# A change to a kernel

A Trainium2 kernel in raw Bass. Each change is traced through the code before it is run; then its result is given, and at the end why.

## The inputs

From the reference program:

~~~python
D_MODEL = 1024
BATCH = 1
SEQ = 256
DEPTH = 1
PLE_DIM = 256
GMLP_WIDTH = 1024
GMLP_GROUPS = 8
GMLP_CHUNK = 128
MOBA_HEADS = 8
MOBA_HEAD_DIM = 128
MOBA_WIDTH = MOBA_HEADS * MOBA_HEAD_DIM
MOBA_BLOCK = 256
MOBA_TOPK = 3
MOBA_QCHUNK = 32
REL_BUCKETS = 32
REL_MAX_DISTANCE = 1024
PEER_HEADS = 8
PEER_N_KEYS = 128
PEER_N_EXPERTS = PEER_N_KEYS * PEER_N_KEYS
PEER_TOPK = 16
PEER_KEY_DIM = 256
PEER_KEY_HALF = PEER_KEY_DIM // 2
PEER_TOK_CHUNK = 128
IN_WIDTHS = (GMLP_WIDTH, GMLP_WIDTH, MOBA_WIDTH, MOBA_WIDTH, MOBA_WIDTH, D_MODEL, D_MODEL)
IN_TOTAL = sum(IN_WIDTHS)
LN_EPS = 1e-5
NEG_INF = -1e30
_first_inputs = first_inputs
_narrow_inputs = first_inputs
DEPTH_2 = 2
N_MIXERS = 3
HEAD_DIM = 64
N_HEADS = D_MODEL // HEAD_DIM
D_FF = 4 * D_MODEL
ROPE_THETA = 10000.0
NORM_EPS = 1e-6
NEG_INF_2 = -1e30
NSA_KV_GROUPS = 4
NSA_CMP_LEN = 32
NSA_CMP_STRIDE = 16
NSA_CMP_HIDDEN = 4 * HEAD_DIM
NSA_SEL_LEN = 64
NSA_TOP_N = 16
NSA_WINDOW = 512
NSA_SEL_QBLOCK = 32
def setup_inputs(seed=0):
    out = dict(first_inputs(seed))
    for name, value in second_inputs(seed + 1).items():
        if name != "x":
            out[name + "_2"] = value
    for name, value in third_inputs(seed + 2).items():
        if name != "x":
            out[name + "_3"] = value
    return out
def setup_inputs(seed=0):
    import zlib
    import numpy as np
    out = dict(_drawn_inputs(seed))
    spreads = {}
    factors = {'norm_g_2': 8.0,
     'nsa_cmp_pos_2': 6.475,
     'fox_b_f_2': 3.433,
     'c_3': 3.462,
     'ada_w_3': 3.309,
     'ada_b_3': 8.0,
     'norm1_w_3': 8.0,
     'norm2_w_3': 8.0,
     'final_norm_w_3': 7.536,
     'm_w_in_3': 7.485,
     'm_i_bias_3': 24.396,
     'm_f_bias_3': 8.0,
     'm_conv_w_3': 8.0,
     'm_conv_b_3': 64.0,
     'm_norm_w_3': 8.0,
     'm_w_out_3': 7.55,
     'h_w_in_3': 6.355,
     'h_norm_w_3': 64.0,
     'h_w_out_3': 6.298,
     'ffn_w_gate_3': 6.019,
     'ffn_w_up_3': 5.619,
     'ffn_w_down_3': 5.657,
     'moe_router_3': 8.0,
     'moe_w_gate_3': 8.0,
     'moe_w_up_3': 7.524,
     'moe_w_down_3': 7.494}
    for name, (base, spread) in spreads.items():
        noise = np.random.default_rng([zlib.crc32(name.encode()), seed]).standard_normal(out[name].shape)
        drawn = base * np.exp(spread * noise) if base else spread * noise
        out[name] = jnp.asarray(drawn.astype(out[name].dtype))
    for name, factor in factors.items():
        out[name] = (out[name] * factor).astype(out[name].dtype)
    return out
~~~

## The kernel

This version passes the check below. Parts that the changes do not touch are left out, as marked.

~~~python
import math
from contextlib import ExitStack, contextmanager
import concourse.bass as bass
import numpy as np
from concourse import mybir
F32 = mybir.dt.float32
F32R = mybir.dt.float32r
BF16 = mybir.dt.bfloat16
U32 = mybir.dt.uint32
ALU = mybir.AluOpType
ACT = mybir.ActivationFunctionType
AX = mybir.AxisListType
P = 128
TOKENS = 256
TT = TOKENS // P
D = 1024
DK = D // P
CHUNK = 4096
RING = 4
WIDE = 512
# ... lines 21 to 25 left out
HEADS_A, HEADS_B, HEADS_C = 8, 16, 8
KEYS, TOPK, PEER_HEADS = 128, 16, 8
GROUPS, REP, HD = 4, 4, 64
# ... lines 29 to 31 left out
SLOTS = EXPERTS + EXTRA
# ... lines 33 to 90 left out
    rows = [_k_major(a["ada_w_3"][layer][:, n:n + WIDE]) for layer in range(2) for n in range(0, 6 * D, WIDE)]
# ... lines 92 to 148 left out
    bias = np.concatenate([toeplitz[:, :P, :P], toeplitz[:, P:, :]], 2).transpose(1, 0, 2).reshape(P, -1)
# ... lines 150 to 195 left out
    def __init__(self, eng, sem):
        self.eng, self.sem, self.n = eng, sem, 0
# ... lines 198 to 202 left out
    def __init__(self, dram, widths, ring, loaded, used, row_used):
        self.dram, self.widths, self.ring, self.loaded, self.used, self.row_used = dram, widths, ring, loaded, used, row_used
        self.rows = []
        self.asked = 0
        self.taken = 0
        self.pending = False
        self.early = []
# ... lines 210 to 246 left out
    def wait(self, eng, c, turn=None):
# ... lines 248 to 254 left out
class Parts:
    SLOTS = 4
    def __init__(self, stream, kinds, hi, lo, high_ready, split, block_used):
        self.stream, self.hi, self.lo = stream, hi, lo
        self.high_ready, self.split, self.block_used = high_ready, split, block_used
        self.blocks = [(stream.taken + n, kind, q) for n, kind in enumerate(kinds) if kind != "." for q in range(4)]
        self.n_high = self.n_low = self.n_used = 0
# ... lines 262 to 287 left out
        c, _, q = self.blocks[b]
# ... lines 289 to 302 left out
def build(nc, d, widths, offsets):
    ctx = ExitStack()
    with ctx:
# ... lines 306 to 309 left out
        def sbuf(name, shape, dt=F32, mem=ctx):
            return mem.enter_context(buffer(name, shape, dt))
# ... lines 312 to 314 left out
        def signals(*names):
            stage[0] += 1
            sems = [nc.alloc_semaphore(f"{n}_{stage[0]}") for n in names]
            if former:
                nc.clear_and_free_semaphores(former)
            former[:] = sems
            yield sems
# ... lines 322 to 326 left out
        ident = sbuf("ident", [P, P])
        ones = sbuf("ones", [P, TOKENS])
        mask = sbuf("mask", [P, TRI])
        eps_ln = sbuf("eps_ln", [P, 1])
        eps_rms = sbuf("eps_rms", [P, 1])
# ... lines 332 to 334 left out
        ps = ctx.enter_context(nc.psum_tensor("ps", [P, 8, WIDE], F32))
        loaded = [ctx.enter_context(nc.semaphore(f"chunk_loaded_{i}")) for i in range(RING)]
        quarter_loaded = [ctx.enter_context(nc.semaphore(f"quarter_loaded_{i}")) for i in range(3)]
        used = ctx.enter_context(nc.semaphore("chunk_used"))
        row_used = ctx.enter_context(nc.semaphore("row_used"))
# ... lines 340 to 343 left out
        def col(name, n=0, rows=P):
            o = offsets["cols"][name][0] + n
            return cols[0:rows, o:o + 1]
# ... lines 347 to 350 left out
        def product_t(pe, rhs, blocks, at, ready, freed, banks=4):
# ... lines 352 to 365 left out
        def product_n(pe, lhsT, at, ready, freed, tiles=TT, k_tiles=DK):
# ... lines 367 to 380 left out
        PARTS = ("high_ready", "split", "block_used")
# ... lines 382 to 391 left out
        def parts_t(pe, weights, x_parts, at, ready, freed, x_ready=None):
# ... lines 393 to 409 left out
        def parts_n(pe, weights, x_parts, at, ready, freed, x_ready=None, halfway=None):
# ... lines 411 to 434 left out
        def keep_warm(pe, n, bank):
            columns = ones[:].bitcast(BF16)
            for _ in range(n):
                pe.matmul(ps[:, bank, :], columns[:, 0:P], columns, start=True, stop=True, skip_group_check=True)
        def transposes(pe, src, ready, freed, blocks=DK, banks=4, first=0):
            for b in range(blocks):
# ... lines 441 to 444 left out
                last.then_inc(ready, 1)
# ... lines 446 to 448 left out
# ... lines 449 to 454 stand in the diff
        rstd = sbuf("rstd", [P, TT])
# ... lines 456 to 464 left out
        def invert(dve, root, rooted, t, inverted):
            dve.wait_ge(rooted, t + 1)
            dve.reciprocal(rstd[:, t:t + 1], root[:, t:t + 1]).then_inc(inverted, 1)
            dve.wait_ge(inverted, t + 1)
        def mean_square(act, out, of, to):
            return act.activation(out, of, ACT.Square, scale=D ** -0.5, accum_out=to)
        def square_x(act, x_ready, junk, t, x_squared):
# ... lines 472 to 478 stand in the diff
                act.activation(junk(t), halves(x[:, t, :]), ACT.Square, bias=less_mean[:, t:t + 1],
                               accum_out=squares[:, t, 0:1]).then_inc(squared, 1)
                act.wait_ge(squared, t + 1)
                act.activation(y_root[:, t:t + 1], squares[:, t, 0:1], ACT.Sqrt, scale=1.0 / D, bias=eps_ln[:]).then_inc(rooted, 1)
# ... lines 483 to 490 left out
        def layer_norm(dve, step, y, g, b, out, var_ready, rstd_ready, between=lambda n: None):
# ... lines 492 to 505 left out
            for t in range(TT):
# ... lines 507 to 537 stand in the diff
                    if self.whole:
                        act.activation(hT[:, b, :], self.turned_block(b), ACT.Identity, scale=self.gain(b),
                                       bias=self.bias(b)).then_inc(self.turned_read, 1)
            def split(self, dve):
                for b in range(DK):
                    if not self.whole:
                        dve.wait_ge(self.act_hi, b + 1)
                        dve.scalar_tensor_tensor(self.parts[1][:, b, :], self.turned_block(b), self.gain(b), self.parts[0][:, b, :],
                                                 ALU.mult, ALU.subtract).then_inc(self.ready, 1)
                        continue
                    dve.wait_ge(self.turned_read, b + 1)
                    if b % 2:
                        split_block(dve, hT, self.parts, b, self.part_hi, self.ready, b // 2)
                    else:
                        dve.wait_ge(self.act_hi, b // 2 + 1)
                        dve.tensor_tensor(self.parts[1][:, b, :], hT[:, b, :], self.parts[0][:, b, :],
                                          ALU.subtract).then_inc(self.ready, 1)
# ... lines 555 to 819 left out
            def __init__(self, parts):
                self.parts = parts
            def begin(self, sems, mem):
                self.high_ready, self.ready = sems
            def turn(self, pe):
                pe.wait_ge(self.ready, 4)
# ... lines 826 to 835 left out
            def __init__(self, n, scores, logits, values, out, fresh, gate=None):
                self.n, self.scores, self.logits, self.values, self.out = n, scores, logits, values, out
                self.fresh, self.gate = fresh, gate
                self.part = (slice(0, P), slice(P, TRI))
# ... lines 840 to 953 left out
        def feed_forward(kind, tiles, act_func, x_parts, gates=1, starts=True, stops=True, scale_by=None, work=None,
# ... lines 955 to 966 left out
            with signals("up_ready", "acted", "scaled_ready", "full_ready", "high_ready", "hidden_ready", "down_done",
# ... lines 968 to 976 left out
                if work is None:
# ... lines 978 to 984 stand in the diff
# ... lines 985 to 1015 left out
                def _(pe):
# ... lines 1017 to 1061 left out
                    def step(j, i=None):
                        up(j + 1, i)
                        down(j, i)
# ... lines 1065 to 1071 stand in the diff
                    run(pe, step, tiles - 1)
# ... lines 1073 to 1110 left out
                def _(dve):
# ... lines 1112 to 1151 left out
                    def row_part(r, k):
# ... lines 1153 to 1159 left out
                            return
# ... lines 1161 to 1168 stand in the diff
                    split_up(1)
# ... lines 1170 to 1176 left out
        def peer(mem):
# ... lines 1178 to 1478 left out
            with ExitStack() as dense:
# ... lines 1480 to 1488 left out
# ... lines 1489 to 1498 stand in the diff
                        sp.dma_start(mod[g * BAND + ADA_ROWS:(g + 1) * BAND, :],
                                     d["ada"][g * BIAS_ROWS:(g + 1) * BIAS_ROWS, :]).then_inc(bias_loaded, 16)
                    sp.wait_ge(bias_loaded, 16 * (ADA_ROWS // BIAS_ROWS))
# ... lines 1502 to 1507 stand in the diff
                    for t in range(TT):
                        o = halves(x[:, t, :])
# ... lines 1510 to 1520 stand in the diff
# ... lines 1521 to 1640 left out
        def early_down(acted_of, gates, work):
            full = work[:, 1]
            first = stream.taken
            with signals("full_ready", "high_ready", "hidden_ready", "down_done", "down_hi_ready", "down_split") as (
# ... lines 1645 to 1661 left out
                    def load(group):
                        act.wait_ge(full_ready, GROUP * (group + 1))
                        if group == 0:
                            for stored in gates_stored:
                                act.wait_ge(stored, 16 * (TOKENS // SPAN // 2))
                        load_gates(act, gates, group % (KEPT // GROUP), group)
# ... lines 1668 to 1677 left out
                    def scale(j):
                        tokens = lambda ap: ap.rearrange("p (b m) -> p b m", m=SPAN)
                        group = j // GROUP
                        slot = group % (KEPT // GROUP)
                        if j % GROUP == 0 and j >= KEPT:
                            dve.wait_ge(gates_loaded[slot], 16 * (group // (KEPT // GROUP)))
                        dve.tensor_tensor(tokens(full[:, j % 2, :]), tokens(acted_of(j)), gates[:, slot, :, j % GROUP, :],
                                          ALU.mult).then_inc(full_ready, 1)
# ... lines 1686 to 1695 left out
                def _(pe):
                    keep_warm(pe, 7, 0)
                    for j in range(EARLY):
# ... lines 1699 to 1701 left out
                        for t in range(TT):
# ... lines 1703 to 1714 left out
                            for c in range(2):
                                o = c * WIDE
                                last = pe.matmul(ps[:, 4 + 2 * t + c, :], hidden_lo[:, j % 2, tokens], hi[:, o:o + WIDE], start=False,
                                                 stop=False, skip_group_check=True)
                        last.then_inc(down_done, 1)
# ... lines 1720 to 1729 stand in the diff
                else:
                    weighed_y = sbuf("weighed_y", [P, TT, D], mem=own)[:]
                    junk = sbuf("junk", [P, TT, D], mem=own)[:]
                if mixer is not None:
                    weights = weight_parts("nn", sems[:len(PARTS)], own)
                    own_sems = sems[len(PARTS):]
                    mixer.begin(own_sems[:len(mixer.SIGNALS)], own)
# ... lines 1737 to 1742 stand in the diff
# ... lines 1743 to 1745 left out
                    def _(pe):
                        attend.products(pe, attend.fill)
                        mixer.turn(pe)
# ... lines 1749 to 1762 stand in the diff
# ... lines 1763 to 1765 left out
                        act.wait_ge(y_weighed, 1)
# ... lines 1767 to 1771 left out
                    for t in range(TT):
# ... lines 1773 to 1778 left out
                        else:
                            mean_square(act, halves(junk[:, t, :]), y_banks(t), squares[:, t, 0:1]).then_inc(squared, 1)
                            act.wait_ge(squared, t + 1)
                            last = act.activation(y_root[:, t:t + 1], squares[:, t, 0:1], ACT.Sqrt, bias=eps_rms[:])
                        last.then_inc(rooted, 1)
# ... lines 1784 to 1790 stand in the diff
# ... lines 1791 to 1801 left out
                    for t in (1, 0):
# ... lines 1803 to 1808 left out
                        last.then_inc(y_weighed, 1)
                    dve.wait_ge(y_weighed, first_weighed + TT)
                    for t in range(TT):
# ... lines 1812 to 1817 stand in the diff
                        beside.gains(pool)
        def nsa(mem):
            buf, p = params("nsa", mem)
            x_parts = token_parts(mem)
            with ExitStack() as mix:
# ... lines 1823 to 1835 left out
                with signals("params_loaded", "t_ready", "t_read", "n_ready", "n_read", "pool_step", "rot_made", "rotated", "with_sin",
                             "with_cos", "paired", "pairs_copied", *PARTS, *PreNorm.SIGNALS) as (
                        params_loaded, t_ready, t_read, n_ready, n_read, pool_step, rot_made, rotated, with_sin,
                        with_cos, paired, pairs_copied, *sems), ExitStack() as own:
# ... lines 1840 to 1846 stand in the diff
                        sp.dma_start(buf[:], d["nsa"]).then_inc(params_loaded, 16)
                        stream.feed(sp, 6)
# ... lines 1849 to 1855 stand in the diff
# ... lines 1856 to 1886 left out
                    def _(act):
# ... lines 1888 to 1896 left out
                        for a in range(2):
# ... lines 1898 to 1901 left out
# ... lines 1902 to 1908 stand in the diff
# ... lines 1909 to 2123 left out
                attend = Attention(16, scores, logits, lambda i, g, s: v_tok[:, s, of(i)[2], 2 * of(i)[0] + g, :], out,
# ... lines 2125 to 2131 stand in the diff
            x_parts = token_parts(mem)
            with ExitStack() as mix:
# ... lines 2134 to 2142 left out
                with signals("params_loaded", "t_ready", "t_read", "n_ready", "n_read", "act_step", "dve_step", "summed",
                             "turned", "decay_copied", "repeated", "repeated_read", "pool_step", "pick_ready", "parted", *PARTS, *PreNorm.SIGNALS) as (
# ... lines 2145 to 2151 stand in the diff
                    @block.sync
                    def _(sp):
                        sp.dma_start(buf[:], d["fox"]).then_inc(params_loaded, 16)
                        sp.dma_start(buf_end[:], d["end"]).then_inc(params_loaded, 16)
                        stream.feed(sp, 7)
# ... lines 2157 to 2163 stand in the diff
                            at = parts_t(pe, weights, x_parts, at, t_ready, t_read)
# ... lines 2165 to 2192 left out
                    def _(act):
# ... lines 2194 to 2196 left out
                        for at in range(n_t):
# ... lines 2198 to 2207 left out
                            if at == 7:
# ... lines 2209 to 2211 left out
                                act.activation(forget[:, 1], forget[:, 1], ACT.Ln, bias=1.0).then_inc(act_step, 1)
                        weights.high(act, 23)
                        act.wait_ge(turned, 1)
                        act.activation(decay[:], ps[:, 3, 0:TT * HEADS_B].rearrange("p (t h) -> p t h", t=TT),
                                       ACT.Copy).then_inc(decay_copied, 1)
# ... lines 2217 to 2223 stand in the diff
                        weights.low(dve, 7)
# ... lines 2225 to 2267 left out
                attend = Attention(HEADS_B // 2, scores, logits, lambda i, a, s: v[:, s, (2 * i + a) * HD:(2 * i + a) * HD + HD],
                                   lambda i, a: ps[a * HD:a * HD + HD, 4 + i // 2, i % 2 * TOKENS:i % 2 * TOKENS + TOKENS],
# ... lines 2270 to 2280 stand in the diff
                    gated_y = mixer.squares
                else:
# ... lines 2283 to 2293 stand in the diff
                        stream.feed(sp, 2)
                    @block.tensor
                    def _(pe):
                        keep_warm(pe, 22, 0)
                        mixer.turn(pe)
# ... lines 2299 to 2304 stand in the diff
                        mixer.square(act)
# ... lines 2306 to 2309 left out
                        for c in range(2):
                            o = slice(c * WIDE, c * WIDE + WIDE)
                            for t in range(TT):
                                act.wait_ge(x_ready, 1 if c == 0 else 2 + t)
# ... lines 2314 to 2320 stand in the diff
                        return
# ... lines 2322 to 2328 stand in the diff
                        mixer.operands(dve, weights)
                        o = slice(0, WIDE)
                        dve.wait_ge(n_ready, 1)
                        dve.tensor_tensor(gated_y[:, :, o], bank_n(0), spread(gate[:, o], 1, TT), ALU.mult).then_inc(y_gated, 1)
                        dve.wait_ge(y_gated, 1)
                        dve.tensor_tensor(x[:, :, o], x[:, :, o], gated_y[:, :, o], ALU.add).then_inc(x_ready, 1)
                        o = slice(WIDE, D)
                        dve.wait_ge(n_ready, 2)
                        for t in range(TT):
# ... lines 2338 to 2348 stand in the diff
                        sp.dma_start(*ahead).then_inc(ahead_loaded, 16)
                        sp.wait_ge(ahead_loaded, 16)
        class GateRows:
            SIGNALS = ("repeated", "repeated_read")
            def __init__(self, layer, gates):
                self.rows = [layer * 12 + piece * 2 + half for piece in (2, 5) for half in range(2)]
                self.gates = [gate[:, half * WIDE:half * WIDE + WIDE] for gate in gates for half in range(2)]
# ... lines 2356 to 2369 left out
            def __init__(self, shifts, gates, gain):
                super().__init__(0, gates)
                self.shifts, self.gain = shifts, gain
# ... lines 2373 to 2399 left out
            def __init__(self, o, gate, first_w, parts):
                self.o, self.gate, self.first_w, self.parts = o, gate, first_w, parts
# ... lines 2402 to 2444 left out
            def turn(self, pe):
                for b in range(DK):
                    if b >= 4:
                        pe.wait_ge(self.ready, b - 3)
                        keep_warm(pe, 3, b % 4)
                    pe.wait_ge(self.normed, b + 1)
                    for t in range(TT):
                        last = pe.transpose(ps[:, b % 4, t * P:t * P + P], self.o[:, t, b * P:b * P + P], ident[:])
                    last.then_inc(self.turned, 1)
        def mlstm(mem, x_parts, normalise):
# ... lines 2455 to 2464 left out
            with ExitStack() as conv, signals(
# ... lines 2466 to 2470 left out
                    act_step, summed, turned, pool_step, pick_ready, repeated, repeated_read,
# ... lines 2472 to 2478 stand in the diff
# ... lines 2479 to 2491 left out
                def _(sp):
# ... lines 2493 to 2499 stand in the diff
# ... lines 2500 to 2552 left out
                def _(act):
# ... lines 2554 to 2595 left out
                    for p in range(n_pairs):
# ... lines 2597 to 2605 left out
                        if p < TT:
                            act.wait_ge(n_read, 4)
                            act.activation(out_gate[:, p, :], out_gate[:, p, :], ACT.Sigmoid)
                            if p == TT - 1:
                                act.activation(root_of_one[:], ones[:, 0:1], ACT.Sqrt)
# ... lines 2611 to 2617 stand in the diff
# ... lines 2618 to 2687 left out
        def hgrn2(mem, normalise):
# ... lines 2689 to 2725 left out
            with own, signals("t_ready", "t_read", "n_ready", "n_read", "g_copied", "act_step", "dve_step", "diff_ready", "exped",
                              "scaled", "scored", "kept", "placed", "pool_step", "zeroed", "masks_ready", "blocked", "own_keys", "woven", *PARTS, *PreNorm.SIGNALS) as (
# ... lines 2728 to 2734 stand in the diff
                @block.sync
                def _(sp):
# ... lines 2737 to 2743 stand in the diff
# ... lines 2744 to 2777 left out
# ... lines 2778 to 2784 stand in the diff
# ... lines 2785 to 2971 left out
        def mixture(normalise, scratch):
            with signals("logits_ready", "nat_ready", "nat_high", "nat_split", "shares_ready", "exped", "assigned_ready", "ranked",
# ... lines 2974 to 3019 left out
# ... lines 3020 to 3027 stand in the diff
# ... lines 3028 to 3050 left out
                def _(sp):
# ... lines 3052 to 3061 stand in the diff
                    sp.wait_ge(picked_ready, 1)
                    for e in range(EXTRA):
# ... lines 3064 to 3066 left out
                        for f in range(EXPERT_TILES):
                            g = fixed + e * EXPERT_TILES + f
                            sp.wait_ge(down_split, g - 4)
# ... lines 3070 to 3076 stand in the diff
                        for k in range(DK):
# ... lines 3078 to 3188 left out
                def _(dve):
# ... lines 3190 to 3192 left out
                        dve.tensor_tensor(up_part(up_lo, g, half), raw_up(g, half), up_part(up_hi, g, half), ALU.subtract).then_inc(up_split, 1)
# ... lines 3194 to 3200 stand in the diff
                    dve.wait_ge(logits_ready, 1)
# ... lines 3202 to 3369 left out
        def second_and_third(mem):
# ... lines 3371 to 3374 left out
            gain = sbuf("gain", [P, 4, DK], mem=mem)
            held = [mem.enter_context(ExitStack()) for _ in range(4)]
# ... lines 3377 to 3385 stand in the diff
# ... lines 3386 to 3443 left out
~~~

## The check

Each version is built for the chip and then run in the instruction-level simulator with its race detector on. The run must end, and the outputs must be finite and agree with the reference within bounds. A version can fail by a data race, a semaphore race, a deadlock, NaN or inf, wrong values, a read of memory that it has not written, or a refusal by the build. The simulator fills memory that was never written with NaN and refuses most reads of bytes that still belong to an earlier tile.

## Change 1, to the kernel above

~~~diff
--- before.py
+++ after.py
@@ -449,6 +449,7 @@
         x_squares = sbuf("x_squares", [P, TT, 2])
         row_sum = sbuf("row_sum", [P, TT, 2])
         less_mean = sbuf("less_mean", [P, TT])
+        x_rstd = less_mean
         root_of_one = sbuf("root_of_one", [P, 1])
         spare = sbuf("spare", [P, TT])
         x_root, y_root, first_half = moments[:, :, 0], moments[:, :, 1], spare
@@ -472,7 +473,7 @@
             act.wait_ge(x_ready, t + 1)
             mean_square(act, junk[:, t, :], x[:, t, :], x_squares[:, t, 0:1]).then_inc(x_squared, 1)
             act.wait_ge(x_squared, t + 1)
-            act.activation(x_root[:, t:t + 1], x_squares[:, t, 0:1], ACT.Sqrt, bias=eps_rms[:])
+            return act.activation(x_root[:, t:t + 1], x_squares[:, t, 0:1], ACT.Sqrt, bias=eps_rms[:])
         def center(act, mean_ready, junk, squared, rooted):
             for t in range(TT):
                 act.wait_ge(mean_ready, t + 1)
@@ -507,31 +508,38 @@
                 last = dve.scalar_tensor_tensor(out[:, t, :], y[:, t, :], rstd[:, t:t + 1], b, ALU.mult, ALU.add)
                 between(2 + t)
             return last
+        class Turn:
+            SIGNALS = ("x_rooted", "x_inverted", "x_scaled")
+            def __init__(self, sems, xhat):
+                self.rooted, self.inverted, self.scaled = sems
+                self.xhat = xhat
+            def scale(self, dve):
+                for t in range(TT):
+                    dve.wait_ge(self.rooted, t + 1)
+                    dve.reciprocal(x_rstd[:, t:t + 1], x_root[:, t:t + 1]).then_inc(self.inverted, 1)
+                    dve.wait_ge(self.inverted, t + 1)
+                    for o in (slice(0, WIDE), slice(WIDE, D)):
+                        dve.tensor_scalar(self.xhat[:, t, o], x[:, t, o], x_rstd[:, t:t + 1], None, ALU.mult).then_inc(self.scaled, 1)
+            def turn(self, pe):
+                for t in range(TT):
+                    for b in range(DK):
+                        if b % 4 == 0:
+                            pe.wait_ge(self.scaled, 2 * t + b // 4 + 1)
+                        pe.transpose(ps[:, b, t * P:t * P + P], self.xhat[:, t, b * P:b * P + P], ident[:])
         class PreNorm:
-            SIGNALS = ("x_inverted", "x_scaled", "x_turned", "x_turned_read", "x_act_hi", "x_part_hi", "x_part_ready")
-            def __init__(self, gain, x_parts, sems, mem, bias=None, xhat=None, whole=True):
+            SIGNALS = ("x_turned_read", "x_act_hi", "x_part_hi", "x_part_ready")
+            def __init__(self, gain, x_parts, sems, bias=None, whole=True):
                 self.gain, self.parts, self.whole = gain, x_parts, whole
                 self.bias = (lambda b: 0.0) if bias is None else bias
-                self.inverted, self.scaled, self.turned, self.turned_read, self.act_hi, self.part_hi, self.ready = sems
-                self.xhat = sbuf("xhat", [P, TT, D], mem=mem) if xhat is None else xhat
+                self.turned_read, self.act_hi, self.part_hi, self.ready = sems
             def turned_block(self, b):
                 return ps[:, b, 0:TOKENS]
-            def scale(self, dve):
-                dve.reciprocal(rstd[:], x_root[:]).then_inc(self.inverted, 1)
-                dve.wait_ge(self.inverted, 1)
-                for t in range(TT):
-                    dve.tensor_scalar(self.xhat[:, t, :], x[:, t, :], rstd[:, t:t + 1], None, ALU.mult).then_inc(self.scaled, 1)
-            def turn(self, pe):
-                keep_warm(pe, 7, 0)
-                for t in range(TT):
-                    pe.wait_ge(self.scaled, t + 1)
-                    for b in range(DK):
-                        last = pe.transpose(self.turned_block(b)[:, t * P:t * P + P], self.xhat[:, t, b * P:b * P + P], ident[:])
-                        if t == TT - 1:
-                            last.then_inc(self.turned, 1)
+            def lead(self, pe):
+                columns = ones[:].bitcast(BF16)
+                for _ in range(12):
+                    pe.matmul(ps[:, 7, TOKENS:], columns[:, 0:P], columns[:, 0:TOKENS], start=True, stop=True, skip_group_check=True)
             def columns(self, act):
                 for b in range(DK):
-                    act.wait_ge(self.turned, b + 1)
                     if self.parts is not None and (not self.whole or b % 2 == 0):
                         act.activation(self.parts[0][:, b, :], self.turned_block(b), ACT.Identity, scale=self.gain(b),
                                        bias=self.bias(b)).then_inc(self.act_hi, 1)
@@ -978,7 +986,7 @@
                     work = sbuf("work", [P, 2, 2, TOKENS], mem=mem)
                 act_out, full = work[:, 0], work[:, 1]
                 sums = full if gates == 1 else sbuf("sums", [P, 2, 2, TOKENS], mem=mem)
-                norm = None if normalise is None else normalise(norm_sems, mem)
+                norm = None if normalise is None else normalise(norm_sems)
                 block = mem.enter_context(nc.Block())
                 def later(value, i):
                     return value if i is None else i * turn + value
@@ -1065,7 +1073,7 @@
                         if i is None and rows_until(j):
                             sum_rows(rows_until(j))
                     if norm is not None:
-                        norm.turn(pe)
+                        norm.lead(pe)
                     else:
                         keep_warm(pe, 8, 3)
                     up(0)
@@ -1161,8 +1169,6 @@
                         dve.wait_ge(row_step, (DK - 1) * r + k)
                         ins = dve.scalar_tensor_tensor(to, w, rows[0](k), to, ALU.mult, ALU.add)
                         ins.then_inc(row_step if k < DK - 1 else stream.row_used, 1)
-                    if norm is not None:
-                        norm.scale(dve)
                     split_up(0)
                     if norm is not None:
                         norm.split(dve)
@@ -1489,10 +1495,12 @@
                 row_sums = sbuf("row_sums", [P, 4, WIDE], mem=dense)
                 feed_forward("peer", KEYS - EARLY, ACT.Gelu, x_parts, scale_by=gates, starts=False, work=work, ahead=(buf_2[:], d["ln2"]),
                              rows=(lambda k: cond_at[:, k, BAND - 1:BAND], one_at, row_sums))
-            with signals("bias_loaded", "mean_ready", "squared", "rooted", "inverted", "weighed", "normed", "x_squared", "dve_step") as (
-                    bias_loaded, mean_ready, squared, rooted, inverted, weighed, normed, x_squared, dve_step), \
+            with signals("bias_loaded", "mean_ready", "squared", "rooted", "inverted", "weighed", "normed", "x_squared", "dve_step",
+                         *Turn.SIGNALS) as (
+                    bias_loaded, mean_ready, squared, rooted, inverted, weighed, normed, x_squared, dve_step, *turn_sems), \
                     buffer("junk", [P, TT, D]) as junk, nc.Block() as block:
                 z = hT[:].rearrange("p k n -> p (k n)").rearrange("p (t n) -> p t n", t=TT)
+                turn = Turn(turn_sems, z)
                 @block.sync
                 def _(sp):
                     for g in range(ADA_ROWS // BIAS_ROWS):
@@ -1502,6 +1510,7 @@
                 @block.tensor
                 def _(pe):
                     keep_warm(pe, 40, 0)
+                    turn.turn(pe)
                 @block.vector
                 def _(dve):
                     step = Chain(dve, dve_step)
@@ -1510,11 +1519,12 @@
                         step(dve.scalar_tensor_tensor(o, o, 1.0, y_banks(t), ALU.mult, ALU.add, accum_out=row_sum[:, t, 0:1]))
                         dve.tensor_scalar(less_mean[:, t:t + 1], row_sum[:, t, 0:1], -1.0 / D, None, ALU.mult).then_inc(mean_ready, 1)
                     norm_rows(dve, z, p["g"], p["b"], mean_ready, rooted, inverted, weighed, normed)
+                    turn.scale(dve)
                 @block.scalar
                 def _(act):
                     center(act, mean_ready, lambda t: halves(junk[:, t, :]), squared, rooted)
                     for t in range(TT):
-                        square_x(act, normed, junk, t, x_squared)
+                        square_x(act, normed, junk, t, x_squared).then_inc(turn.rooted, 1)
         def load_gates(act, gates, slot, group):
             src = kept_gates.rearrange("b p (g n) -> b p g n", n=GROUP * SPAN)
             src = src[:, :, group, :] if type(group) is int else src[:, :, bass.ds(group, 1), :].rearrange("b p a n -> b p (a n)")
@@ -1720,10 +1730,11 @@
                     stream.taken += EARLY // 4
                     stream.pending = False
         def post_norm(g, mixer=None, beside=None, attend=None, scratch=None):
-            with signals("n_ready", "n_read", "squared", "rooted", "inverted", "y_weighed", "x_ready", "x_squared", *PARTS,
-                         *(mixer.SIGNALS if mixer else ()), *(beside.SIGNALS if beside else ()),
+            with signals("n_ready", "n_read", "squared", "rooted", "inverted", "y_weighed", "x_ready", "x_squared",
+                         *Turn.SIGNALS, *PARTS, *(mixer.SIGNALS if mixer else ()), *(beside.SIGNALS if beside else ()),
                          *(attend.SIGNALS if attend else ())) as (
-                    n_ready, n_read, squared, rooted, inverted, y_weighed, x_ready, x_squared, *sems), ExitStack() as own:
+                    n_ready, n_read, squared, rooted, inverted, y_weighed, x_ready, x_squared, x_rooted, x_inverted, x_scaled,
+                    *sems), ExitStack() as own:
                 first_weighed = 0 if mixer is None else 1
                 if scratch is not None:
                     weighed_y, junk = (scratch[:, n * TT * D:(n + 1) * TT * D].rearrange("p (t n) -> p t n", t=TT) for n in range(2))
@@ -1737,6 +1748,7 @@
                     attend.begin(own_sems[len(mixer.SIGNALS):], own)
                 if beside is not None:
                     beside.begin(sems[len(PARTS):])
+                turn = Turn((x_rooted, x_inverted, x_scaled), weighed_y)
                 block = own.enter_context(nc.Block())
                 if mixer is not None:
                     @block.sync
@@ -1749,14 +1761,17 @@
                         for at in range(2):
                             parts_n(pe, weights, mixer.parts, at, n_ready, n_read, mixer.ready)
                         keep_warm(pe, 24, 0)
+                        turn.turn(pe)
                 else:
                     @block.tensor
                     def _(pe):
                         if beside is not None:
                             beside.select(pe)
-                            keep_warm(pe, 14, 0)
+                            pe.wait_ge(beside.repeated_read, len(beside.rows))
+                            keep_warm(pe, 5, 0)
                         else:
                             keep_warm(pe, 27, 0)
+                        turn.turn(pe)
                 @block.scalar
                 def _(act):
                     if mixer is not None:
@@ -1784,7 +1799,7 @@
                     for t in range(TT):
                         if beside is not None:
                             beside.keep(act, t)
-                        square_x(act, x_ready, junk, t, x_squared)
+                        square_x(act, x_ready, junk, t, x_squared).then_inc(turn.rooted, 1)
                 @block.vector
                 def _(dve):
                     if mixer is not None:
@@ -1812,6 +1827,7 @@
                         invert(dve, y_root, rooted, t, inverted)
                         dve.scalar_tensor_tensor(x[:, t, :], weighed_y[:, t, :], rstd[:, t:t + 1], x[:, t, :], ALU.mult,
                                                  ALU.add).then_inc(x_ready, 1)
+                    turn.scale(dve)
                 if beside is not None:
                     @block.gpsimd
                     def _(pool):
@@ -1840,7 +1856,7 @@
                     pairs = n_rope // 2
                     part_sin = sbuf("part_sin", [P, 2, 2, TOKENS], mem=own)
                     weights = weight_parts("ttttn.", sems[:len(PARTS)], own)
-                    norm = PreNorm(lambda b: col("norm_g", b), x_parts, sems[len(PARTS):], own)
+                    norm = PreNorm(lambda b: col("norm_g", b), x_parts, sems[len(PARTS):])
                     block = own.enter_context(nc.Block())
                     @block.sync
                     def _(sp):
@@ -1849,7 +1865,7 @@
                         sp.wait_ge(params_loaded, 16)
                     @block.tensor
                     def _(pe):
-                        norm.turn(pe)
+                        norm.lead(pe)
                         def rotate(n):
                             pe.wait_ge(t_read, 2 * n + 2)
                             if n >= 2:
@@ -1902,7 +1918,6 @@
                             last.then_inc(pairs_copied, 1)
                     @block.vector
                     def _(dve):
-                        norm.scale(dve)
                         weights.low(dve, 1)
                         norm.split(dve)
                         def sin(n):
@@ -2125,7 +2140,7 @@
                                    lambda i, g: False, gate)
                 post_norm(p["post1"], mixer=HeadsT(x_parts), attend=attend)
             feed_forward("relu2", MLP_TILES, ACT.Relu, x_parts,
-                         normalise=lambda *place: PreNorm(lambda b: col("norm_g", DK + b), x_parts, *place, whole=False))
+                         normalise=lambda norm_sems: PreNorm(lambda b: col("norm_g", DK + b), x_parts, norm_sems, whole=False))
             post_norm(p["post2"])
         def fox(mem, buf_end):
             buf, p = params("fox", mem)
@@ -2145,7 +2160,7 @@
                         params_loaded, t_ready, t_read, n_ready, n_read, act_step, dve_step, summed, turned, decay_copied, repeated,
                         repeated_read, pool_step, pick_ready, parted, *sems), ExitStack() as own:
                     weights = weight_parts("t.tttnn", sems[:len(PARTS)], own)
-                    norm = PreNorm(lambda b: col("norm_g", 2 * DK + b), x_parts, sems[len(PARTS):], own, xhat=v)
+                    norm = PreNorm(lambda b: col("norm_g", 2 * DK + b), x_parts, sems[len(PARTS):])
                     n_t = 4 * 4 + 1
                     pairs = HEADS_B // 2
                     block = own.enter_context(nc.Block())
@@ -2157,7 +2172,7 @@
                         sp.wait_ge(params_loaded, 32)
                     @block.tensor
                     def _(pe):
-                        norm.turn(pe)
+                        norm.lead(pe)
                         at = parts_t(pe, weights, x_parts, 0, t_ready, t_read, norm.ready)
                         at = product_t(pe, hT, [(0, HEADS_B)], at, t_ready, t_read)
                         for _ in range(3):
@@ -2217,7 +2232,6 @@
                         weights.high(act, 24)
                     @block.vector
                     def _(dve):
-                        norm.scale(dve)
                         weights.low(dve, 1)
                         norm.split(dve)
                         step = Chain(dve, dve_step)
@@ -2270,11 +2284,11 @@
                                    lambda i, a: i % 2 == 0)
                 post_norm(p["post1"], mixer=HeadsT(x_parts), attend=attend, scratch=key_bias[:].rearrange("p h n -> p (h n)"))
             feed_forward("relu2", MLP_TILES, ACT.Relu, x_parts,
-                         normalise=lambda *place: PreNorm(lambda b: col("norm_g", 3 * DK + b), x_parts, *place, whole=False))
+                         normalise=lambda norm_sems: PreNorm(lambda b: col("norm_g", 3 * DK + b), x_parts, norm_sems, whole=False))
         def add_gated(gate, mixer=None, beside=None, ahead=None):
-            with signals("n_ready", "n_read", "y_gated", "x_ready", "x_squared", "ahead_loaded", *PARTS, *(mixer.SIGNALS if mixer else ()),
-                         *(beside.SIGNALS if beside else ())) as (
-                    n_ready, n_read, y_gated, x_ready, x_squared, ahead_loaded, *sems), ExitStack() as own:
+            with signals("n_ready", "n_read", "y_gated", "x_ready", "x_squared", "ahead_loaded", *Turn.SIGNALS, *PARTS,
+                         *(mixer.SIGNALS if mixer else ()), *(beside.SIGNALS if beside else ())) as (
+                    n_ready, n_read, y_gated, x_ready, x_squared, ahead_loaded, x_rooted, x_inverted, x_scaled, *sems), ExitStack() as own:
                 if mixer is not None:
                     weights = weight_parts("nn", sems[:len(PARTS)], own)
                     mixer.begin(sems[len(PARTS):], own)
@@ -2283,11 +2297,14 @@
                     gated_y = sbuf("gated_y", [P, TT, D], mem=own)
                 if beside is not None:
                     beside.begin(sems[len(PARTS):])
+                turn = Turn((x_rooted, x_inverted, x_scaled), gated_y)
                 block = own.enter_context(nc.Block())
                 if beside is not None:
                     @block.tensor
                     def _(pe):
                         beside.select(pe)
+                        pe.wait_ge(beside.repeated_read, len(beside.rows))
+                        turn.turn(pe)
                 if mixer is not None:
                     @block.sync
                     def _(sp):
@@ -2299,6 +2316,7 @@
                         for at in range(2):
                             parts_n(pe, weights, mixer.parts, at, n_ready, n_read, mixer.ready)
                         keep_warm(pe, 14, 0)
+                        turn.turn(pe)
                 @block.scalar
                 def _(act):
                     if mixer is not None:
@@ -2314,7 +2332,8 @@
                                 mean_square(act, gated_y[:, t, o], x[:, t, o], x_squares[:, t, c:c + 1]).then_inc(x_squared, 1)
                                 if c == 1:
                                     act.wait_ge(x_squared, TT + 2 + t)
-                                    act.activation(x_root[:, t:t + 1], x_squares[:, t, 1:2], ACT.Sqrt, bias=first_half[:, t:t + 1])
+                                    act.activation(x_root[:, t:t + 1], x_squares[:, t, 1:2], ACT.Sqrt,
+                                                   bias=first_half[:, t:t + 1]).then_inc(turn.rooted, 1)
                             if c == 0:
                                 act.wait_ge(x_squared, TT)
                                 act.activation(first_half[:], x_squares[:, :, 0], ACT.Identity, bias=eps_rms[:]).then_inc(x_squared, 1)
@@ -2322,7 +2341,7 @@
                     for t in range(TT):
                         if beside is not None:
                             beside.keep(act, t)
-                        square_x(act, x_ready, gated_y, t, x_squared)
+                        square_x(act, x_ready, gated_y, t, x_squared).then_inc(turn.rooted, 1)
                 @block.vector
                 def _(dve):
                     if mixer is not None:
@@ -2338,11 +2357,14 @@
                             dve.tensor_tensor(gated_y[:, t, o], bank_n(1)[:, t, :], gate[:, o], ALU.mult).then_inc(y_gated, 1)
                             dve.wait_ge(y_gated, t + 2)
                             dve.tensor_tensor(x[:, t, o], x[:, t, o], gated_y[:, t, o], ALU.add).then_inc(x_ready, 1)
+                        turn.scale(dve)
                         return
                     for t in range(TT):
                         dve.tensor_tensor(halves(gated_y[:, t, :]), y_banks(t), halves(gate), ALU.mult).then_inc(y_gated, 1)
                         dve.wait_ge(y_gated, t + 1)
                         dve.tensor_tensor(x[:, t, :], x[:, t, :], gated_y[:, t, :], ALU.add).then_inc(x_ready, 1)
+                    if ahead is None:
+                        turn.scale(dve)
                 if ahead is not None:
                     @block.sync
                     def _(sp):
@@ -2472,7 +2494,7 @@
                     qk_ready, biased, exped, scored, multiplied, divided, near_ready, far_ready, probs_turned, turned_copied,
                     weighted, parted, *sems):
                 weights = weight_parts("t.tnnnn", sems[:len(PARTS)], conv)
-                norm = normalise(x_parts, sems[len(PARTS):], conv, out_gate)
+                norm = normalise(x_parts, sems[len(PARTS):])
                 raw = sbuf("raw", [P, DK, before + TOKENS], mem=conv)
                 hT_flat = hT[:].rearrange("p k n -> p (k n)")
                 raw_flat = raw[:].rearrange("p k n -> p (k n)")
@@ -2493,7 +2515,7 @@
                     stream.feed(sp, 7)
                 @block.tensor
                 def _(pe):
-                    norm.turn(pe)
+                    norm.lead(pe)
                     at = parts_t(pe, weights, x_parts, 0, t_ready, t_read, norm.ready)
                     at = product_t(pe, hT, [(0, HEADS_C), (HEADS_C, HEADS_C)], at, t_ready, t_read)
                     at = parts_t(pe, weights, x_parts, at, t_ready, t_read)
@@ -2611,7 +2633,6 @@
                 @block.vector
                 def _(dve):
                     step = Chain(dve, dve_step)
-                    norm.scale(dve)
                     weights.low(dve, 1)
                     norm.split(dve)
                     dve.memset(raw[:, :, 0:before], 0.0).then_inc(pad_ready, 1)
@@ -2728,7 +2749,7 @@
                     t_ready, t_read, n_ready, n_read, g_copied, act_step, dve_step, diff_ready, exped,
                     scaled, scored, kept, placed, pool_step, zeroed, masks_ready, blocked, own_keys, woven, *sems):
                 weights = weight_parts("ttttnnnn", sems[:len(PARTS)], own)
-                norm = normalise(x_parts, sems[len(PARTS):], own, out_gate)
+                norm = normalise(x_parts, sems[len(PARTS):])
                 log_f = cum
                 soft = hT
                 block = own.enter_context(nc.Block())
@@ -2737,7 +2758,7 @@
                     stream.feed(sp, 8)
                 @block.tensor
                 def _(pe):
-                    norm.turn(pe)
+                    norm.lead(pe)
                     at = 0
                     for _ in range(4):
                         at = parts_t(pe, weights, x_parts, at, t_ready, t_read, norm.ready if at == 0 else None)
@@ -2778,7 +2799,6 @@
                 @block.vector
                 def _(dve):
                     step = Chain(dve, dve_step)
-                    norm.scale(dve)
                     weights.low(dve, 1)
                     norm.split(dve)
                     weights.low(dve, 23)
@@ -3020,8 +3040,7 @@
                 act_out = hT[:, 0, :].rearrange("p (a n) -> p a n", a=2)
                 hid = hT[:, 1, :].rearrange("p (a n) -> p a n", a=2)
                 flat = ring[:].rearrange("p a n -> p (a n)")
-                xhat = flat[:, RING * CHUNK - TT * D:].rearrange("p (t n) -> p t n", t=TT)
-                norm = normalise(norm_sems, own, xhat)
+                norm = normalise(norm_sems)
                 block = own.enter_context(nc.Block())
                 tiles = SLOTS * EXPERT_TILES
                 fixed = EXPERTS * EXPERT_TILES
@@ -3052,10 +3071,8 @@
                     def load(g, src):
                         sp.dma_start(chunk(g), src).then_inc(chunk_loaded[g % 5], 16)
                     sp.dma_start(buf[:], d["router"]).then_inc(router_loaded, 16)
-                    for g in range(4):
+                    for g in range(5):
                         load(g, d["experts"][g])
-                    sp.wait_ge(norm.turned, DK)
-                    load(4, d["experts"][4])
                     for g in range(5, fixed):
                         sp.wait_ge(down_split, g - 4)
                         load(g, d["experts"][g])
@@ -3070,7 +3087,7 @@
                             load(g, d["experts"][bass.ds(at + f, 1)].rearrange("a p n -> (a p) n"))
                 @block.tensor
                 def _(pe):
-                    norm.turn(pe)
+                    norm.lead(pe)
                     pe.wait_ge(norm.turned_read, DK)
                     pe.wait_ge(router_loaded, 16)
                     for t in range(TT):
@@ -3194,7 +3211,6 @@
                     def seats(slots):
                         return dve.tensor_tensor(seat[:, :, slots, :], spread(spread(position, 1, slots.stop - slots.start), 1, TT),
                                                  spread(place[:, :, slots], 3, P), ALU.is_equal)
-                    norm.scale(dve)
                     dve.tensor_copy(unit[:], ident[:]).then_inc(unit_made, 1)
                     for half in range(2):
                         up_low(0, half)
@@ -3377,9 +3393,9 @@
             gates = [sbuf("ada_gate", [P, D], mem=held[n]) for n in range(4)][::-1]
             held.reverse()
             post_norm(p_end["post2"], beside=Modulation(shifts, gates[0:2], gain))
-            def norm(n, x_parts, sems, mem, xhat=None):
-                return PreNorm(lambda b: gain[:, n, b:b + 1], x_parts, sems, mem,
-                               lambda b: shifts[:, n, b // 4, b % 4:b % 4 + 1], xhat)
+            def norm(n, x_parts, sems):
+                return PreNorm(lambda b: gain[:, n, b:b + 1], x_parts, sems,
+                               lambda b: shifts[:, n, b // 4, b % 4:b % 4 + 1])
             def gate(n):
                 return gates[n][:]
             with ExitStack() as own:
~~~

### Trace

**Step 1. The hunks in order.**
- `x_rstd = less_mean`: alias, [P, 2].
- `square_x` returns its Sqrt instruction.
- New class `Turn` with semaphores `x_rooted`, `x_inverted`, `x_scaled`. `scale` writes `x_rstd` and `xhat`. `turn` writes `ps[:, b, 0:256]`, banks 0..7.
- `PreNorm` loses `scale`, `turn`, `xhat` and `x_turned`. It gains `lead`, 12 matmuls into `ps[:, 7, 256:512]`. `columns` loses `act.wait_ge(self.turned, b + 1)`.
- `feed_forward`, `nsa`, `fox`, `mlstm`, `hgrn2`, `mixture`: `norm.turn` becomes `norm.lead`, `norm.scale` is removed, constructors are shortened.
- Peer tail: `Turn(turn_sems, z)`, with `z` aliasing `hT`.
- `post_norm`: `Turn` on `weighed_y`, and PE waits for `repeated_read` when `beside` is set.
- `add_gated`: `Turn` on `gated_y`; `scale` without a mixer runs only `if ahead is None`.
- `mixture`: five chunks load at once, and the wait on `norm.turned` is gone.

**Step 2. Semaphore counts in `Turn`.** `rooted` receives one increment per t, and DVE waits for t+1. `scaled` receives two per t. PE waits `2 * t + b // 4 + 1`: (t0,b0)→1, (t0,b4)→2, (t1,b0)→3, (t1,b4)→4. These match the halves 0:512 and 512:1024. One engine increments each semaphore, so every wait has a single meaning.

**Step 3. Unpacking.** In `post_norm` and `add_gated` the three Turn names precede `*PARTS` in both the name list and the tuple, so `sems[:len(PARTS)]` still starts at PARTS. `PreNorm.SIGNALS` has four names and `__init__` unpacks four.

**Step 4. Deadlock in `add_gated`.** With `beside`, PE runs `turn.turn` unconditionally, while DVE scales only `if ahead is None`. A call with both arguments would hang on `x_scaled`. The call sites are left out. In `post_norm`, `len(beside.rows)` is 4 for `GateRows`; the increments of `repeated_read` are left out too, so no hang is shown.

**Step 5. The alias `x_rstd`/`less_mean`.** In the peer tail, `center` reads `less_mean[:, t]` as bias. DVE overwrites it after `x_rooted ≥ t+1`. That count comes from the Sqrt in `square_x`, which follows ACT's own `wait_ge(squared, t + 1)` for both t in `center`. The reads have completed by then.

**Step 6. The `xhat` buffers.**
- `post_norm`: `weighed_y[:, t]` is read by the instruction that increments `x_ready`; ACT waits `x_ready ≥ t+1` before the root, and DVE waits on the root. Ordered.
- `add_gated` without mixer: ACT writes `gated_y[:, t]` as junk and waits `x_squared` before the Sqrt. Ordered per t.
- With mixer: the t=0 root waits `x_squared ≥ 4`, which covers both c=0 squares, `first_half` and (c1, t0); t=1 waits for 5. Ordered.
- Peer tail: the reads of `z` sit in `norm_rows`, which is left out; the chain `normed` → root is the visible order.

**Step 7. Transposes against readers of y in PSUM.** `early_down` places y for tile t in banks `4 + 2 * t + c`, so t=1 occupies banks 6 and 7. The t=0 transposes write banks 4..7 after `scaled ≥ 2`. Has every read of y for t=1 finished? In `post_norm`, `dve.wait_ge(y_weighed, first_weighed + TT)` covers DVE's reads. ACT's square of `y_banks(1)` is awaited by `squared ≥ 2` before `square_x`. In `add_gated` without mixer, DVE waits `y_gated ≥ 2` before `scale`. With mixer, `y_gated ≥ 3` precedes it. In the peer tail, `step(...)` and the t=1 centring precede `x_rooted`. No conflict appears here.

**Step 8. The block boundary.** The transposes carry no increment, and `columns` no longer waits. The reads in the next block rely on the end of `nc.Block()` ordering all engines. The removed `scale` relied on the same boundary for `x_root`, whose Sqrt had no increment. The boundary's code is not printed, so it counts neither way.

**Step 9. `lead` against `columns`.** The waits removed with `PreNorm.turn` include PE's wait on `x_scaled` and ACT's wait on `x_turned`. Before the change, `keep_warm(pe, 7, 0)` preceded the transposes, and ACT read bank b only after `turned ≥ b + 1`. Now PE opens the block with
`pe.matmul(ps[:, 7, TOKENS:], columns[:, 0:P], columns[:, 0:TOKENS], ...)` twelve times, with no `then_inc`. ACT's loop reads `self.turned_block(b)` = `ps[:, b, 0:TOKENS]` with no wait at all: b=0 bank 0, b=4 bank 4, b=7 bank 7, columns 0..255, all 128 partitions. `lead` writes bank 7, columns 256..511, all 128 partitions, since `columns[:, 0:P]` is 128 wide. The bytes are disjoint, so the transposed data survive; `start=True` clears only written-bits. The bank and all four quadrants are shared. Is there a chain from the `lead` matmuls to ACT's read at b=7? `lead` signals nothing, and `columns` has lost its only wait. In `mixture`, PE next waits on `norm.turned_read`; in `fox` and `mlstm` it waits through `norm.ready`. Those run from ACT and DVE towards PE, the wrong direction. The Trainium skill, "PSUM — Partial Sum Buffer", states that a TensorE write and a ScalarE read in one bank and quadrant collide even at disjoint columns, and that the guard has to be by bank, not by address. The constant 12 leaves the separation to timing: twelve matmuls of 256 columns against seven or more earlier activations. What ACT runs before `columns` in each block is left out. The printed lines show an unordered PE write and ACT read of bank 7.

**Step 10. The same pair on DVE.** With `whole=False`, `split` reads `turned_block(7)` after `act_hi ≥ 8` only, which says nothing about `lead`. It is a second unordered access of bank 7, first reached in the `feed_forward` after `nsa`'s first `post_norm`.

**Step 11. Legality and space.** `lead`: bf16 stationary [128,128], moving [128,256], fp32 output of 256 columns inside one bank. The transposes are fp32 into 128 columns. `tensor_scalar` takes SBUF operands with an fp32 pointer scalar. One `xhat` allocation disappears and nothing is added. Each boundary block gains three semaphores while `PreNorm` drops three.

**Step 12. `mixture` and written data.** `xhat` no longer lives in the tail of `ring`, so chunk 4 has no remaining reader to wait for, and `chunk_loaded[4]` is counted as before. Each `PreNorm` needs a preceding Turn: `nsa` follows the peer tail, the others follow `post_norm` or `add_gated`. In `post_norm` with a mixer, `keep_warm(pe, 24, 0)` precedes the transposes on PE, so bank 0 ends with transposed data.

**Step 13. Weighing.** Counts, aliases and the PSUM reads of y close on printed waits. The possible hang of step 4 rests on unprinted call sites. The fault shown is step 9: bank 7 is written by `lead` and read by `columns` with no semaphore between them, first in the `nsa` block. The overlap in time depends on the schedule and may not occur, which leaves a real chance of passing, but the missing order holds on every schedule. The forecast is a data race in the form of a PSUM bank conflict.

Verdict before the run: it fails with a data race (chance of passing: 42 in 100).

### Result

The version failed with a data race.

~~~text
PsumBankConflict: PSUM bank conflict (core 0): Activation READ(ps) and the earlier PE WRITE(ps) both use PSUM bank 7, partitions 0-31, and nothing orders them: the earlier instruction is PE instruction #6867 and engine Activation is only synchronized with PE instructions through #6855.
Prior Instruction I-12911 :  PE Matmult out=[dt.float32@ps_set+3840:[[4096, 128], [1, 256]]] in=[dt.bfloat16@ones_set:[[512, 128], [1, 256]], dt.bfloat16@ones_set:[[512, 128], [1, 128]]] start_tensor_calc=True stop_tensor_calc=True tile_size=(128, 128) tile_position=(0, 0) 
Current Instruction I-13463 : ACT Activation out=[dt.float32@hT_set+1792:[[2048, 128], [1, 256]]] in=[dt.float32@ps_set+3584:[[4096, 128], [1, 256]], 0, dt.float32@cols_set+47:[[203, 128], [1, 1]], 0] func=ActivationFunctionType.Identity  update:S[x_turned_read_13]++1
~~~

## Trying a fix

Step 9 found this: PE #6867 is the twelfth `lead` matmul (`ps_set+3840`, bank 7 from column 256), ACT reads `ps_set+3584` as `turned_block(7)`, and ACT knows PE only through #6855, twelve earlier. `lead` must signal; ACT must wait before b=7, which also orders step 10's DVE read.

~~~diff
--- before.py
+++ after.py
@@ -528,9 +528,9 @@
                         pe.transpose(ps[:, b, t * P:t * P + P], self.xhat[:, t, b * P:b * P + P], ident[:])
         class PreNorm:
-            SIGNALS = ("x_turned_read", "x_act_hi", "x_part_hi", "x_part_ready")
+            SIGNALS = ("x_led", "x_turned_read", "x_act_hi", "x_part_hi", "x_part_ready")
             def __init__(self, gain, x_parts, sems, bias=None, whole=True):
                 self.gain, self.parts, self.whole = gain, x_parts, whole
                 self.bias = (lambda b: 0.0) if bias is None else bias
-                self.turned_read, self.act_hi, self.part_hi, self.ready = sems
+                self.led, self.turned_read, self.act_hi, self.part_hi, self.ready = sems
             def turned_block(self, b):
                 return ps[:, b, 0:TOKENS]
@@ -538,7 +538,11 @@
                 columns = ones[:].bitcast(BF16)
                 for _ in range(12):
-                    pe.matmul(ps[:, 7, TOKENS:], columns[:, 0:P], columns[:, 0:TOKENS], start=True, stop=True, skip_group_check=True)
+                    last = pe.matmul(ps[:, 7, TOKENS:], columns[:, 0:P], columns[:, 0:TOKENS], start=True, stop=True,
+                                     skip_group_check=True)
+                last.then_inc(self.led, 1)
             def columns(self, act):
                 for b in range(DK):
+                    if b == DK - 1:
+                        act.wait_ge(self.led, 1)
                     if self.parts is not None and (not self.whole or b % 2 == 0):
                         act.activation(self.parts[0][:, b, :], self.turned_block(b), ACT.Identity, scale=self.gain(b),
~~~

The last `lead` matmul completes after the other eleven, so one increment orders all twelve before ACT's bank 7 reads; with `whole=False`, `act_hi` carries that order to DVE. `PreNorm` then holds five semaphores, against seven before the change. `lead` waits for nothing, so the new wait should not hang. Left-out unpacking likely adapts, as it did for four names. The remaining risk is a later fault hidden by this early stop, such as step 4's possible hang. Chance of passing: 80 in 100.

The patched version passed the check.

The run confirms that the new increment and wait order bank 7 for the check, and that the left-out unpacking takes five names; on a chip the version was not run. The patch cures the fault. It holds back, until `lead` is done, ACT's work from b=7 on and whatever waits for that work; the reads of the other banks may still overlap `lead`. A wait at the head of `columns` would also do, holding back more reads. That #6867 is the twelfth matmul remains likely, since the boundary's instructions are left out.

## Why change 1 failed

The rule comes from the Trainium skill, "PSUM — Partial Sum Buffer": two engines must be kept apart by bank and quadrant, even at disjoint columns. In the original kernel the warm-up wrote bank 0 ahead of the transposes on PE, so the wait on `self.turned` covered it as well.

On a chip an overlap raises `PSUM_COLLISION` and corrupts reads; whether the two overlap in time is not run.

The trace in hindsight. Steps 9 and 10 held: ACT's read and, where `whole` is false, DVE's read of bank 7 both lacked an order after `lead`.

Step 13 is false where the overlap "may not occur, which leaves a real chance of passing": the message objects because "nothing orders them", so timing could not save the check.

Step 8 rested on left-out boundary code; the order that the message grants ACT, and the passing run, indicate that the boundary covers the transposes. Step 4 rested on left-out call sites; the patched version ends, so that hang does not arise in the simulator. Step 6's peer tail and step 13's "first in the `nsa` block" also rested on left-out lines; the latter remains likely. Step 13 also says too much where counts, aliases and the PSUM reads of y "close on printed waits": `norm_rows` and one branch of ACT's loop in `post_norm` are left out.

To carry over. When a change removes a wait before PSUM reads or adds filler matmuls, list the banks that PE, ACT and DVE touch and look for an order, by a chain of semaphores or a barrier, between any two accesses, reads or writes, of different engines to one bank and quadrant. Disjoint columns do not separate them.
